# A change to a kernel

A Trainium2 kernel in Tile. Each change is traced through the code before it is run; then its result is given, and at the end why.

## The inputs

From the reference program:

~~~python
D_MODEL = 1024
BATCH = 1
SEQ = 512
DEPTH = 2
GROUP_W = D_MODEL // 2
HEAD_DIM = 64
N_HEADS = GROUP_W // HEAD_DIM
D_MIX = 3 * GROUP_W
NORM_EPS = 1e-6
DECAY_LORA = 64
ICL_LORA = 64
RWKV_IN = 3 * GROUP_W + DECAY_LORA + ICL_LORA
GN_EPS = 64e-5
CONV_W = 4
LRU_C = 8.0
Q_LORA = D_MODEL // 4
KV_LORA = D_MODEL // 8
QK_NOPE = 64
QK_ROPE = 32
V_DIM = HEAD_DIM
ROPE_BASE = 10000.0
Q_BLOCK = 128
SPLITS = (RWKV_IN, GROUP_W, GROUP_W, GROUP_W, Q_LORA, KV_LORA, QK_ROPE, GROUP_W)
D_IN = RWKV_IN + GROUP_W + GROUP_W + GROUP_W + Q_LORA + KV_LORA + QK_ROPE + GROUP_W
kernel_name = "hybrid_rwkv7_rglru_mla_heads"
~~~

The reference program's inputs, by name, type and shape:

~~~text
x: float32 [1, 512, 1024]
ln_g: float32 [2, 1024]
w_in: float32 [2, 1024, 4128]
rwkv_mu: float32 [2, 1664]
rwkv_w0: float32 [2, 512]
rwkv_w2: float32 [2, 64, 512]
rwkv_a0: float32 [2, 512]
rwkv_a2: float32 [2, 64, 512]
rwkv_k_k: float32 [2, 512]
rwkv_k_a: float32 [2, 512]
rwkv_r_k: float32 [2, 8, 64]
rwkv_lnx_g: float32 [2, 512]
rwkv_lnx_b: float32 [2, 512]
lru_conv_w: float32 [2, 4, 512]
lru_conv_b: float32 [2, 512]
lru_ga_w: float32 [2, 8, 64, 64]
lru_ga_b: float32 [2, 512]
lru_gx_w: float32 [2, 8, 64, 64]
lru_gx_b: float32 [2, 512]
lru_lam: float32 [2, 512]
lru_out_g: float32 [2, 512]
mla_q_norm_g: float32 [2, 256]
mla_w_uq: float32 [2, 256, 768]
mla_kv_norm_g: float32 [2, 128]
mla_w_ukv: float32 [2, 128, 1024]
mla_out_g: float32 [2, 512]
w_out: float32 [2, 1536, 1024]
final_g: float32 [1024]
~~~

## The kernel

This version passes the check below. Parts that the changes do not touch are left out, as marked.

~~~python
from contextlib import ExitStack
import concourse.bass as bass
import concourse.tile as tile
from concourse import mybir
from concourse._compat import with_exitstack
F32 = mybir.dt.float32
F32R = mybir.dt.float32r
BF16 = mybir.dt.bfloat16
I32 = mybir.dt.int32
AF = mybir.ActivationFunctionType
ALU = mybir.AluOpType
AX = mybir.AxisListType
PSUM = bass.MemoryType.PSUM
T = 512
D = 1024
DEPTH = 2
NH = 8
EPS = 1e-6
GN_EPS = 64e-5
LAT = 416
NEG = -1e30
EH = 0.6065306597126334
_VEC = [
    ("mu", 13), ("w0", 4), ("a0", 4), ("k_k", 4), ("k_a", 4), ("r_k", 4), ("lnx_g", 4), ("lnx_b", 4),
    ("cw", 16), ("cb", 4), ("ga_b", 4), ("gx_b", 4), ("lam", 4), ("out_g", 4), ("mla_g", 4), ("qn_g", 2), ("kvn_g", 1), ("ln_g", 8),
]
VO = {}
_o = 0
for _n, _c in _VEC:
    VO[_n] = _o
    _o += _c
NV = _o
_CST = [("ident", 128), ("amask", 128), ("cen", 128)]
CO = {}
_o = 0
for _n, _c in _CST:
    CO[_n] = (_o, _o + _c)
    _o += _c
NCST = _o
@with_exitstack
def body(ctx, tc, x, wc, wl, wo, w2a2, gagx, wuq, wukv, vec, ln_g, fin_g, cst, out, depth=DEPTH):
    nc = tc.nc
    V, A, G = nc.vector, nc.scalar, nc.gpsimd
    P1 = ctx.enter_context(tc.tile_pool(name="p1", bufs=1))
    SB = ctx.enter_context(tc.tile_pool(name="sb", bufs=1))
    PS = ctx.enter_context(tc.tile_pool(name="ps", bufs=1, space=PSUM))
    DR = ctx.enter_context(tc.tile_pool(name="dr", bufs=1, space=bass.MemoryType.DRAM))
    cnt = [0]
    QS, QH = "sssssussussu", "sssus,ssssu,uuu,u sssus,ssssu,uuu,u sssus,ssssu,uuu,u u,uuu,uu,uuuuuuuu"
    BN = (2, 2, 0, 0)
    ORD1 = "M0 L0 L1 C0 M1 C1 P0 L2 O0 M2 U1 O1 C2 U2 P1 L3 M3 C3 U0 P2 O2"
    ORD2 = "G0 U3 G1 P3 G2 Z0 Z1 O3 G3 X0 f4 Z2 f0 f1 J0 f2 J1 K0 f3 V0 K1 V1 f5 V2 V3"
    ORD3 = "B0 H0 H1 H2 H3 A3 H4 H5 H6 H7 N0 A2 B1 g0 g1 R0 t0 t6 t1 t2 t4 Y0 t5 t3 t7 T0 g2 g3 T1"
    LO = "0ig12uw3yvcm"
    Q1 = "aoooottttaaaooookvvqvkqvkqkqqqqq"
    WA, WB, WC, WD = 4, 2, 2, 5
    def tl(tag, shape, dt=F32, bufs=1):
        cnt[0] += 1
        return SB.tile(list(shape), dt, tag=tag, name=f"{tag}_{cnt[0]}", bufs=bufs)
    def g2(shape=(128, 512)):
        return tl("g2", shape, F32, bufs=11)
    def c2(shape=(128, 512), dt=F32):
        return tl("c2", shape, dt, bufs=7)
    def c4(shape, dt=F32):
        return tl("c4", shape, dt, bufs=10)
    def c8(shape):
        return tl("c8", shape, F32, bufs=1)
    def am(shape):
        return tl("am", shape, F32, bufs=2)
    def sm(shape):
        return tl("sm", shape, F32, bufs=24)
    def ps(shape=(128, 512)):
        cnt[0] += 1
        return PS.tile(list(shape), F32, tag="ps", name=f"ps_{cnt[0]}", bufs=2)
    def ck(shape=(128, 512)):
        cnt[0] += 1
        return PS.tile(list(shape), F32, tag="ck", name=f"ck_{cnt[0]}", bufs=2)
    def acc(shape=(128, 512)):
        cnt[0] += 1
        return PS.tile(list(shape), F32, tag="acc", name=f"acc_{cnt[0]}", bufs=4)
    def spill():
        cnt[0] += 1
        return DR.tile([128, 512], F32, name=f"dr_{cnt[0]}")
    last = [None]
    cur = [None]
    SETS = {"S": "sigmoid_and_others", "E": "natural_log_exp_and_others", "Q": "sqrt_and_others"}
    NOSYNC = mybir.DependencyInfo(mybir.DependencyClass.NoSync, mybir.DependencyReason.DATA)
    def chained(ins):
        ins = getattr(ins, "ins", ins)
        if last[0] is not None:
            tc.add_manual_dep(ins, last[0].name, NOSYNC, reason="table order")
        last[0] = ins
    PE = nc.tensor
    def act(out, in_, func, **kw):
        st = {AF.Sigmoid: "S", AF.Tanh: "S", AF.Sqrt: "Q"}.get(func, "E")
        if cur[0] != st:
            chained(A.preload_act_table_set(SETS[st]))
            cur[0] = st
        chained(A.activation(out=out, in_=in_, func=func, **kw))
    def copy(out, in_, **kw):
        i = A.activation(out=out, in_=in_, func=AF.Copy, **kw)
        return getattr(i, "ins", i)
    C = P1.tile([128, NCST], F32, name="C")
    xv = x.rearrange("(n p) d -> p n d", p=128)
    hsrc = {(tt, n): xv[:, tt, n * 512:(n + 1) * 512] for tt in range(4) for n in range(2)}
    h, hss, hg, xn = {}, {}, {}, {}
    def norm_gains(g):
        gb = c4([128, D])
        nc.sync.dma_start(out=gb, in_=g.partition_broadcast(128))
        return gb
    def x_load(tt):
        h[tt] = c4([128, D])
        for n in range(2):
            nc.sync.dma_start(out=h[tt][:, n * 512:(n + 1) * 512], in_=hsrc[tt, n])
    vecs = P1.tile([128, DEPTH, NV], F32, name="vecs")
    cmk = g2([128, 2, 128])
    raws, gb0 = {}, c4([128, D])
    def raw_weights(j, hf):
        raws[j, hf] = tl("wr", [128, 512], F32, bufs=3)
        nc.sync.dma_start(out=raws[j, hf], in_=wc[0, j, :, 4 * hf:4 * hf + 4, :].rearrange("p k c -> p (k c)"))
    loads = {
        "i": lambda: nc.sync.dma_start(out=C[:, 0:128], in_=cst[:, 0:128]),
        "v": lambda: nc.sync.dma_start(out=vecs, in_=vec),
        "c": lambda: nc.sync.dma_start(out=C[:, 128:NCST], in_=cst[:, 128:NCST]),
        "g": lambda: nc.sync.dma_start(out=gb0, in_=ln_g[0].partition_broadcast(128)),
        "m": lambda: nc.sync.dma_start(out=cmk, in_=cst[:, NCST + 1280:NCST + 1536].rearrange("p (a b) -> p a b", a=2)),
        "u": lambda: raw_weights(12, 0),
# ... lines 128 to 130 left out
    for t in LO:
        x_load(int(t)) if t.isdigit() else loads[t]()
    def cc(n):
        return C[:, CO[n][0]:CO[n][1]]
    ident, amask, cen = cc("ident"), cc("amask"), cc("cen")
    bones = P1.tile([128, 128], F32R, name="bones")
    cmask = P1.tile([128, 128], F32, name="cmask")
    ones2 = P1.tile([128, 2], F32, name="ones2")
    G.memset(ones2, 1.0)
    smask = P1.tile([128, 8, 64], F32, name="smask")
    G.memset(smask, 1.0)
    G.memset(smask[:, :, 0:1], 0.0)
    omu = P1.tile([128, DEPTH, 13], F32, name="omu")
    def rsqrt(ms, shape, tag=None):
        y, t = [tl(tag, shape, bufs=2) if tag else sm(shape) for _ in range(2)]
        V.tensor_scalar(out=y.bitcast(I32), in0=ms.bitcast(I32), scalar1=1, scalar2=None, op0=ALU.logical_shift_right)
        V.tensor_scalar(out=y.bitcast(I32), in0=y.bitcast(I32), scalar1=-1.0, scalar2=float(0x5F3759DF), op0=ALU.mult, op1=ALU.add)
        for _ in range(3):
            V.tensor_tensor(out=t, in0=y, in1=y, op=ALU.mult)
            V.scalar_tensor_tensor(out=t, in0=t, scalar=-0.5, in1=ms, op0=ALU.mult, op1=ALU.mult)
            V.scalar_tensor_tensor(out=y, in0=t, scalar=1.5, in1=y, op0=ALU.add, op1=ALU.mult)
        return y
    def f(ap):
        return ap.bitcast(F32)
    def split(src, H, L, eng_l=None):
        copy(H, src)
        return (eng_l or V).tensor_tensor(out=L, in0=src, in1=f(H), op=ALU.subtract)
    behind, hc = [], {}
    wn = [0]
    wmod = [4]
    def weights(src, n=512, raw=None):
        if raw is None:
            raw = tl("wr", [128, n], F32, bufs=3)
            nc.sync.dma_start(out=raw, in_=src)
        H = tl("wH", [128, n], F32R, bufs=4)
        L = tl("wL", [128, n], F32R, bufs=4)
        wn[0] += 1
        i = copy(H, raw)
        if behind:
            tc.add_manual_dep(i, behind.pop(0).name, NOSYNC, reason="issue order")
        (V if wn[0] % wmod[0] == 0 else G).tensor_tensor(out=L, in0=raw, in1=f(H), op=ALU.subtract)
        return H, L
    def mm3(o, a, b, start, stop):
        PE.matmul(o, a[0], b[0], start=start, stop=False)
        PE.matmul(o, a[0], b[1], start=False, stop=False)
        PE.matmul(o, a[1], b[0], start=False, stop=stop)
    def h_half(tt, n):
        if n == 0:
            hss[tt] = sm([128, 2])
        junk = g2()
        A.activation(out=junk, in_=h[tt][:, n * 512:(n + 1) * 512], func=AF.Square, scale=1.0 / 32.0, accum_out=hss[tt][:, n:n + 1])
    def h_rstd(tt):
        ms = sm([128, 1])
        V.scalar_tensor_tensor(out=ms, in0=hss[tt][:, 0:1], scalar=EPS, in1=hss[tt][:, 1:2], op0=ALU.add, op1=ALU.add)
        return rsqrt_ln(ms, [128, 1])
    def rsqrt_ln(ms, shape):
        y, t = sm(shape), sm(shape)
        act(y, ms, AF.Ln)
        act(y, y, AF.Exp, scale=-0.5)
        V.tensor_tensor(out=t, in0=y, in1=y, op=ALU.mult)
        V.scalar_tensor_tensor(out=t, in0=t, scalar=-0.5, in1=ms, op0=ALU.mult, op1=ALU.mult)
        V.scalar_tensor_tensor(out=y, in0=t, scalar=1.5, in1=y, op0=ALU.add, op1=ALU.mult)
        return y
    sp8 = P1.tile([128, DEPTH, 4], F32, name="sp8")
    nsp8 = P1.tile([128, DEPTH, 4], F32, name="nsp8")
# ... lines 196 to 198 left out
        V.scalar_tensor_tensor(out=l0, in0=lam, scalar=-1.0, in1=lam, op0=ALU.mult, op1=ALU.min)
        act(l1, l0, AF.Exp)
        V.tensor_scalar(out=l2, in0=l1, scalar1=2.0, scalar2=None, op0=ALU.add)
        V.reciprocal(out=l3, in_=l2)
        V.tensor_tensor(out=l1, in0=l1, in1=l3, op=ALU.mult)
        V.tensor_tensor(out=l2, in0=l1, in1=l1, op=ALU.mult)
        V.tensor_scalar(out=l3, in0=l2, scalar1=1.0 / 17.0, scalar2=1.0 / 15.0, op0=ALU.mult, op1=ALU.add)
# ... lines 206 to 208 left out
        V.tensor_tensor(out=l3, in0=l3, in1=l1, op=ALU.mult)
        V.tensor_scalar(out=l0, in0=lam, scalar1=-1.0, scalar2=0.0, op0=ALU.mult, op1=ALU.max)
        V.scalar_tensor_tensor(out=l0, in0=l3, scalar=2.0, in1=l0, op0=ALU.mult, op1=ALU.add)
        V.tensor_scalar(out=sp8, in0=l0, scalar1=8.0, scalar2=None, op0=ALU.mult)
        V.tensor_scalar(out=nsp8, in0=l0, scalar1=-8.0, scalar2=None, op0=ALU.mult)
    def norm_start(l, gb):
        xn[l] = (tl("xH", [128, 8, T], F32R), tl("xL", [128, 8, T], F32R), gb)
    def norm_gain(l, tt, n):
        hg[tt, n] = g2()
        (G, V)[n].tensor_tensor(out=hg[tt, n], in0=h[tt][:, n * 512:(n + 1) * 512], in1=xn[l][2][:, n * 512:(n + 1) * 512], op=ALU.mult)
    def norm_tile(l, tt):
# ... lines 220 to 222 left out
        for j in range(2):
            p = ps([128, 4, 128])
            if l == 0:
                s = slice(512 * j, 512 * j + 512)
                src = g2()
                V.scalar_tensor_tensor(out=src, in0=h[tt][:, s], scalar=rs, in1=gb[:, s], op0=ALU.mult, op1=ALU.mult)
            else:
                src = hg[tt, j]
                V.tensor_scalar(out=src, in0=src, scalar1=rs, scalar2=None, op0=ALU.mult)
            for k in range(4):
                PE.transpose(p[:, k, :], src[:, k * 128:(k + 1) * 128], ident)
            xh = xH[:, 4 * j:4 * j + 4, c]
            hc[tt] = copy(xh, p)
            i = V.tensor_tensor(out=xL[:, 4 * j:4 * j + 4, c], in0=p, in1=f(xh), op=ALU.subtract)
        return i
    ov = out.rearrange("(n p) d -> p n d", p=128)
    def final_tile(tt):
        rs = h_rstd(tt)
        for n in range(2):
            y = hg[tt, n]
            if n:
                V.tensor_scalar(out=y, in0=y, scalar1=rs, scalar2=None, op0=ALU.mult)
            else:
                copy(y, y, scale=rs)
            (nc.sync, nc.scalar)[n].dma_start(out=ov[:, tt, n * 512:(n + 1) * 512], in_=y)
    def one_layer(l):
        def vc(n, j):
            o = VO[n] + j
            return vecs[:, l, o:o + 1]
        xH, xL, _ = xn[l]
        def xk(k):
            return xH[:, k, :], xL[:, k, :]
        def proj(j, halves=False):
            if halves:
                o = acc()
                W = [weights(wc[l, j, :, 4 * hf:4 * hf + 4, :].rearrange("p k c -> p (k c)"), raw=raws.pop((j, hf), None)) for hf in range(2)]
# ... lines 259 to 269 left out
        def proj_parts(j):
            o = acc()
            def part(hf):
                H, L = weights(wc[l, j, :, 4 * hf:4 * hf + 4, :].rearrange("p k c -> p (k c)"))
                for k in range(4):
                    s = slice(k * 128, (k + 1) * 128)
                    kk = 4 * hf + k
                    mm3(o, (H[:, s], L[:, s]), xk(kk), kk == 0, kk == 7)
            return o, [lambda: part(0), lambda: part(1)]
        def gate_raw(j, o=None):
            o = o or proj(j)
            z = g2()
            copy(z, o)
            return z
        def silu(z):
            s = g2()
            act(s, z, AF.Sigmoid)
            G.tensor_tensor(out=z, in0=z, in1=s, op=ALU.mult)
            return z
        def gate(j, o=None):
            return silu(gate_raw(j, o))
        def token_sums(sq):
            o = ck([128, 8])
            for tt in range(4):
                PE.matmul(o[:, 2 * tt:2 * tt + 2], sq[:, tt * 128:(tt + 1) * 128], ones2, start=True, stop=True)
            return o
        def mix_rstd(s, root=rsqrt):
            ms = sm([128, 8])
            V.tensor_scalar(out=ms, in0=s, scalar1=1.0 / 512.0, scalar2=EPS, op0=ALU.mult, op1=ALU.add)
            return root(ms, [128, 8])
        def ysplit(y, eng=None):
            t = c4([128, 2, T], F32R)
            split(y, t[:, 0, :], t[:, 1, :], eng or V)
            return t
        def out_steps(m, y):
            W, os = {}, {}
            def step(n, tt, k):
                if tt == 0 and k == 0:
                    W[n] = [weights(wo[l, m, n, :, i, :]) for i in range(4)]
                if k == 0:
                    os[n, tt] = tl("hp", [128, 512], bufs=3), acc()
                    nc.sync.dma_start(out=os[n, tt][0], in_=hsrc[tt, n])
                hp, o = os[n, tt]
# ... lines 313 to 320 left out
        def out_parts(m, y, rs):
            os = {}
            def part(n, k):
                if k == 0:
                    for tt in range(4):
                        os[tt] = tl("hp", [128, 512], bufs=3), acc()
                        nc.sync.dma_start(out=os[tt][0], in_=hsrc[tt, n])
                W = weights(wo[l, m, n, :, k, :])
                for tt in range(4):
                    c = slice(tt * 128, (tt + 1) * 128)
                    mm3(os[tt][1], (y[k][:, 0, c], y[k][:, 1, c]), W, k == 0, k == 3)
                for tt in range(4) if k == 3 else ():
                    hp, o = os[tt]
                    V.scalar_tensor_tensor(out=hp, in0=o, scalar=rs[:, 2 * tt:2 * tt + 1], in1=hp, op0=ALU.mult, op1=ALU.add)
# ... lines 335 to 338 left out
        def out_proj(m, y, rs, final):
            if final:
                if l + 1 < depth:
                    norm_start(l + 1, norm_gains(ln_g[l + 1]))
                else:
                    xn[depth] = (None, None, norm_gains(fin_g))
            for n in range(2):
                hps, os = {}, {}
                def start(tt):
                    hps[tt] = tl("hp", [128, 512], bufs=3)
                    nc.sync.dma_start(out=hps[tt], in_=hsrc[tt, n])
                    os[tt] = acc()
                def mm(tt, k, W):
                    c = slice(tt * 128, (tt + 1) * 128)
                    mm3(os[tt], (y[k][:, 0, c], y[k][:, 1, c]), W, k == 0, k == 3)
                def finish(tt):
                    o, hp = os[tt], hps[tt]
                    if final and n == 0:
                        h[tt] = c4([128, D])
                    hv = h[tt][:, n * 512:(n + 1) * 512] if final else hp
                    if rs is None:
                        V.tensor_tensor(out=hv, in0=o, in1=hp, op=ALU.add)
                    else:
                        V.scalar_tensor_tensor(out=hv, in0=o, scalar=rs[:, 2 * tt:2 * tt + 1], in1=hp, op0=ALU.mult, op1=ALU.add)
                    if not final or l + 1 < depth:
# ... lines 364 to 366 left out
                    if final:
                        h_half(tt, n)
                        norm_gain(l + 1, tt, n)
                        if n == 1:
                            norm_tile(l + 1, tt) if l + 1 < depth else final_tile(tt)
                if final and n == 1:
                    W = [weights(wo[l, m, n, :, k, :]) for k in range(4)]
# ... lines 374 to 378 left out
                else:
                    for tt in range(4):
                        start(tt)
                    for k in range(4):
                        W = weights(wo[l, m, n, :, k, :])
                        for tt in range(4):
                            mm(tt, k, W)
                        if k == 1 and callable(rs):
                            rs = rs()
                    for tt in range(4):
                        finish(tt)
        wmod[0] = WD
        def mixed(j, halves=False):
            o = proj(j, halves)
            pd = tl("hp", [128, T + 1], bufs=3)
            G.memset(pd[:, 0:1], 0.0)
            copy(pd[:, 1:T + 1], o, scale=vc("mu", j))
            m = g2()
            V.scalar_tensor_tensor(out=m, in0=o, scalar=omu[:, l, j:j + 1], in1=pd[:, 0:T], op0=ALU.mult, op1=ALU.add)
            return m
        w2, wa, wlo = c4([128, 2, T], F32R), c4([128, 2, T], F32R), c4([128, 2, T], F32R)
        lo, hi = slice(0, 64), slice(64, 128)
        for i, rr in enumerate((lo, hi)):
            wf = g2()
            nc.sync.dma_start(out=wf, in_=w2a2[l, i])
            copy(w2[:, i, :], wf)
            G.tensor_tensor(out=wlo[:, i, :], in0=wf, in1=f(w2[:, i, :]), op=ALU.subtract)
        m = mixed(12, True)
        act(m[lo], m[lo], AF.Tanh)
        for i, (rr, ro) in enumerate(((lo, hi), (hi, lo))):
            split(m[rr], wa[rr, i, :], wa[ro, i, :])
        AM = [am([128, 32, 128]) for _ in range(2)]
        UV = tl("UV", [128, 4, 8, 128])
        PC = tl("PC", [128, 4, 8], bufs=2)
        BT, AR, bonus = [], [], []
        def head_sums(s):
            H, L = c2(dt=F32R), c2(dt=F32R)
            split(s, H, L)
            o = ps()
            PE.matmul(o, bones, H, start=True, stop=False)
            PE.matmul(o, bones, L, start=False, stop=True)
            return o
        def ch8(ap):
            return ap.rearrange("p (c s) -> p c s", c=8)
        def ch42(ap, par):
            return ap.rearrange("p (c e s) -> p c e s", c=4, e=2)[:, :, par, :]
        sig, mix = {}, {}
        def low_rank(p):
            c = slice(p * 128, (p + 1) * 128)
            for i, (n, rr) in enumerate((("w0", lo), ("a0", hi))):
                o = ps()
                PE.matmul(o, w2[:, i, c], wa[:, i, :], start=True, stop=False)
                PE.matmul(o, wlo[:, i, c], wa[:, i, :], start=False, stop=True)
                s = g2()
                act(s, o, AF.Sigmoid, bias=vc(n, p))
                sig[n, p] = s
        def mixes(p):
            mix[p] = mixed(p, p == 0), mixed(4 + p), mixed(8 + p)
        def chain(p):
# ... lines 438 to 443 left out
            Q = cl
            act(Q, cl, AF.Exp, scale=EH)
            sq = c2()
            A.activation(out=sq, in_=k, func=AF.Square, scale=vc("k_k", p))
            o = head_sums(sq)
            V.tensor_scalar(out=sq, in0=o, scalar1=1e-24, scalar2=None, op0=ALU.max)
            y, t = g2(), c2()
            act(y, sq, AF.Ln, scale=65536.0)
            act(y, y, AF.Exp, scale=-0.5)
            V.tensor_tensor(out=t, in0=y, in1=y, op=ALU.mult)
            V.scalar_tensor_tensor(out=t, in0=t, scalar=-32768.0, in1=sq, op0=ALU.mult, op1=ALU.mult)
            V.scalar_tensor_tensor(out=y, in0=t, scalar=1.5, in1=y, op0=ALU.add, op1=ALU.mult)
            kk = y
            V.scalar_tensor_tensor(out=kk, in0=k, scalar=vc("k_k", p), in1=y, op0=ALU.mult, op1=ALU.mult)
            ar = c4([128, 2, T])
            V.scalar_tensor_tensor(out=ch8(ar[:, 0, :]), in0=ch8(kk), scalar=-256.0, in1=pw[:, :, 0:64], op0=ALU.mult, op1=ALU.mult)
            b = kk
            V.scalar_tensor_tensor(out=b, in0=kk, scalar=256.0, in1=a, op0=ALU.mult, op1=ALU.mult)
            V.tensor_scalar(out=a, in0=a, scalar1=1.0, scalar2=vc("k_a", p), op0=ALU.subtract, op1=ALU.mult)
            V.scalar_tensor_tensor(out=k, in0=a, scalar=1.0, in1=k, op0=ALU.add, op1=ALU.mult)
            G.tensor_tensor(out=ch8(ar[:, 1, :]), in0=ch8(r), in1=pw[:, :, 1:65], op=ALU.mult)
            copy(PC[:, p, :], pw[:, :, 64])
            bk = c4([128, 8, 2, 64])
            for par in range(2):
                G.tensor_tensor(out=bk[:, par::2, par, :], in0=ch42(b, par), in1=ch42(Q, par), op=ALU.mult)
                G.tensor_tensor(out=bk[:, par::2, 1 - par, :], in0=ch42(k, par), in1=ch42(Q, par), op=ALU.mult)
            AR.append(ar)
            mix[p] += (bk,)
        def bonus_term(p):
            r, k, v, _ = mix[p]
            bo = r
            V.scalar_tensor_tensor(out=bo, in0=r, scalar=vc("r_k", p), in1=k, op0=ALU.mult, op1=ALU.mult)
            o = head_sums(bo)
            V.tensor_tensor(out=bo, in0=o, in1=v, op=ALU.mult)
            A.activation(out=bo, in_=bo, func=AF.Identity, bias=vc("lnx_b", p))
            bd = spill()
            nc.sync.dma_start(out=bd, in_=bo)
            bonus.append(bd)
        def products(p):
            ar, bk = AR[p], mix[p][3]
            for par in range(2):
                os = ps([128, 4, 128]), ck([128, 4, 128])
                for cp in range(4):
                    for e in range(2):
                        rr = slice(e * 64, (e + 1) * 64)
                        ch = 2 * cp + par
                        PE.matmul(os[e][:, cp, :].rearrange("p (x s) -> p x s", x=2), bk[rr, ch, :, :].rearrange("p x s -> p (x s)"),
                                  ar[rr, :, ch * 64:(ch + 1) * 64], start=True, stop=True)
                for e in range(2):
                    V.tensor_tensor(out=AM[par][:, p * 8 + e * 4:p * 8 + e * 4 + 4, :], in0=os[e],
                                    in1=amask.unsqueeze(1).to_broadcast([128, 4, 128]), op=ALU.mult)
            bt = c4([128, 8, 128])
            for j in range(2):
                o = ps()
                for i in range(4):
                    PE.transpose(o[:, i * 128:(i + 1) * 128], bk[:, 4 * j + i, :, :].rearrange("p x s -> p (x s)"), ident)
                copy(bt[:, 4 * j:4 * j + 4, :].rearrange("p a b -> p (a b)"), o)
            BT.append(bt)
        def values(p):
            v = mix[p][2]
            o = ps([128, 4, 128])
            for cp in range(4):
                PE.matmul(o[64:128, cp, :], v[:, (2 * cp) * 64:(2 * cp + 1) * 64], cen, start=True, stop=True)
                PE.matmul(o[0:64, cp, :], v[:, (2 * cp + 1) * 64:(2 * cp + 2) * 64], cen, start=True, stop=True)
            copy(UV[64:128, p, 0::2, :], o[64:128])
            copy(UV[0:64, p, 1::2, :], o[0:64])
        gza = []
        steps = {"L": low_rank, "M": mixes, "C": chain, "O": bonus_term, "P": products, "U": values}
        def run(order):
            for s in order.split():
                steps[s[0]](int(s[1]))
        run(ORD1)
        if l == 0:
            decay_rates()
        wmod[0] = WA
        gza = []
        def gate_a(p):
            z = gate(13 + p)
            zd = spill()
            nc.sync.dma_start(out=zd, in_=z)
            gza.append(zd)
        steps["G"] = gate_a
        gz = []
        steps["Z"] = lambda j: gz.append(gate(21 + j))
        yb = []
        stb = {}
        gw = tl("w2", [128, 2, 4, 64])
        nc.sync.dma_start(out=gw, in_=gagx[l])
        st = {}
        def lru_a(*js, o=None):
            for j in js:
                o = o or proj(17 + j)
                ub = g2([128, T + 3])
                G.memset(ub[:, 0:3], 0.0)
                copy(ub[:, 3:], o)
                xc = g2()
                A.activation(out=xc, in_=o, func=AF.Identity, scale=vc("cw", 12 + j), bias=vc("cb", j))
                for t in range(3):
                    V.scalar_tensor_tensor(out=xc, in0=ub[:, t:t + T], scalar=vc("cw", 4 * t + j), in1=xc, op0=ALU.mult, op1=ALU.add)
                gt = []
                for w in range(2):
                    o = ps()
                    for e in range(2):
                        hr = slice(64 * e, 64 * e + 64)
                        PE.matmul(o[hr, :], gw[hr, w, j, :], xc[hr, :], start=True, stop=True)
                    s = g2()
                    act(s, o, AF.Sigmoid, bias=vc("gx_b" if w else "ga_b", j))
                    gt.append(s)
                G.tensor_tensor(out=gt[1], in0=gt[1], in1=xc, op=ALU.mult)
                th = g2()
                act(th, gt[0], AF.Tanh, scale=sp8[:, l, j:j + 1])
                st[j] = (gt[0], gt[1], th)
                o = None
        def lru_b(*js):
            for j in js:
                a, bx, th = st[j]
                act(a, a, AF.Exp, scale=nsp8[:, l, j:j + 1])
                a2 = g2()
                G.tensor_tensor(out=a2, in0=a, in1=a, op=ALU.mult)
                V.scalar_tensor_tensor(out=a2, in0=a2, scalar=1.0, in1=th, op0=ALU.add, op1=ALU.mult)
                V.tensor_scalar(out=a2, in0=a2, scalar1=1.0e-34, scalar2=None, op0=ALU.max)
                st[j] += (a2,)
            for j in js:
                a, bx, th, a2 = st[j]
                act(a2, a2, AF.Sqrt)
                G.tensor_tensor(out=bx, in0=bx, in1=a2, op=ALU.mult)
                hs = th
                V.tensor_tensor_scan(out=hs, data0=a, data1=bx, initial=0.0, op0=ALU.mult, op1=ALU.add)
                sq = a2
                if j == 0:
                    stb[0] = tl("sqn", [128, T])
                    A.activation(out=stb[0], in_=hs, func=AF.Square)
                else:
                    A.activation(out=sq, in_=hs, func=AF.Square)
                    G.tensor_tensor(out=stb[0], in0=stb[0], in1=sq, op=ALU.add)
                V.scalar_tensor_tensor(out=hs, in0=hs, scalar=vc("out_g", j), in1=gz[j], op0=ALU.mult, op1=ALU.mult)
                yb.append(hs)
        inv = {}
        def substitute():
            X = c4([128, 32, 32])
            for q in range(4):
                par, blk = q // 2, q % 2
                rows = slice(32 * q, 32 * q + 32)
                V.transpose(out=X[rows].rearrange("p t s -> p (t s)"), in_=AM[par][rows, :, blk * 32:(blk + 1) * 32].rearrange("p s t -> p t s"))
            tm = tl("xt", [128, 240])
            for k in range(1, 31):
                n = 31 - k
                tv = tm[:, 0:n * k].rearrange("p (t s) -> p t s", t=n)
                V.tensor_tensor(out=tv, in0=X[:, k + 1:32, k:k + 1].to_broadcast([128, n, k]),
                                in1=X[:, k:k + 1, 0:k].to_broadcast([128, n, k]), op=ALU.mult)
                V.tensor_tensor(out=X[:, k + 1:32, 0:k], in0=X[:, k + 1:32, 0:k], in1=tv, op=ALU.add)
            V.memset(X.rearrange("p t s -> p (t s)")[:, 0:1024:33], 1.0)
            X1 = inv["X1"] = c4([128, 32, 32])
            V.transpose(out=X1.rearrange("p s y -> p (s y)"), in_=X.rearrange("p t s -> p s t"))
            TT = inv["T"] = c8([128, 32, 64])
            for q in range(4):
                par, blk = q // 2, q % 2
                rows = slice(32 * q, 32 * q + 32)
                if blk == 1:
                    G.memset(TT[rows, :, 0:32], 0.0)
                V.transpose(out=TT[rows, :, blk * 32:(blk + 1) * 32].rearrange("p s t -> p t s"), in_=X[rows].rearrange("p t s -> p (t s)"))
        def corner_left(hf):
            go = ck([128, 16, 32])
            for i in range(16):
                for par in range(2):
                    r0 = slice(64 * par, 64 * par + 32)
                    r1 = slice(64 * par + 32, 64 * par + 64)
                    sy = 16 * hf + i
                    PE.matmul(go[r1, i, :], AM[par][r0, sy, 32:64], inv["X1"][r0, :, sy], start=True, stop=True)
            gs = inv[hf] = c2([128, 16, 32])
            for par in range(2):
                r1 = slice(64 * par + 32, 64 * par + 64)
                copy(gs[r1], go[r1])
        def corner_right(hf):
            xo, TT = ck([128, 16, 32]), inv["T"]
            for i in range(16):
                for par in range(2):
                    r0 = slice(64 * par, 64 * par + 32)
                    r1 = slice(64 * par + 32, 64 * par + 64)
                    PE.matmul(xo[r0, i, :], inv[hf][r1, i, :], TT[r1, 16 * hf + i, 32:64], start=True, stop=True)
            for par in range(2):
                r0 = slice(64 * par, 64 * par + 32)
                copy(TT[r0, 16 * hf:16 * hf + 16, 32:64], xo[r0])
        R0 = []
        def a_values(p):
            wmod[0] = WB
            if p == 0:
                R0.extend(c4([128, 4, 4, 64]) for _ in range(2))
            o = ck([128, 8, 64])
            for e in range(2):
                for cp in range(4):
                    for par in range(2):
                        kr_ = slice(64 * (1 - par), 64 * (1 - par) + 64)
                        ur = slice(64 * par, 64 * par + 64)
                        PE.matmul(o[ur, e * 4 + cp, :], AM[par][kr_, p * 8 + e * 4 + cp, 0:64], UV[kr_, p, 2 * cp + par, e * 64:(e + 1) * 64],
                                  start=True, stop=True)
            for e in range(2):
                copy(R0[e][:, p, :, :], o[:, 4 * e:4 * e + 4, :])
        PX = {}
        def fill(n):
            if n % 2 == 0:
                PX[n // 2] = proj_parts((24, 17, 18)[n // 2])
            PX[n // 2][1][n % 2]()
            if n == 1:
                gz.append(gate(24, PX[0][0]))
            elif n % 2:
                lru_a(n // 2 - 1, o=PX[n // 2][0])
        steps.update({"X": lambda _: substitute(), "J": corner_left, "K": corner_right, "V": a_values, "f": fill})
        yts = []
        vr = tl("vr", [128, 4, 4, 2])
        S = [None] * 8
        def chunk(ch):
            cp, par = ch // 2, ch % 2
            ur = slice(64 * par, 64 * par + 64)
            rt = None
            if ch:
                rt = c2([128, 2, 4, 64])
                uo = [ck([128, 4, 64]) for _ in range(2)]
                for p in range(4):
                    for e in range(2):
                        hr = slice(64 * e, 64 * e + 64)
                        PE.matmul(uo[e][ur, p, :], AR[p][hr, 0, ch * 64:(ch + 1) * 64], S[ch][hr, p, :], start=True, stop=True)
                for e in range(2):
                    V.tensor_tensor(out=rt[ur, e, :, :], in0=uo[e][ur, :, :], in1=R0[e][ur, :, cp, :], op=ALU.add)
            to = ck([128, 2, 4, 64])
            for e in range(2):
                for p in range(4):
                    r = rt[ur, e, p, :] if ch else R0[e][ur, p, cp, :]
                    PE.matmul(to[ur, e, p, :], inv["T"][ur, p * 8 + e * 4 + cp, :], r, start=True, stop=True)
            copy(UV[ur, :, ch, 0:64], to[ur, 0])
            V.tensor_copy(out=UV[ur, :, ch, 64:128], in_=to[ur, 1])
            if ch < 7:
                so = ck([128, 4, 64])
                for p in range(4):
                    for e in range(2):
                        hr = slice(64 * e, 64 * e + 64)
                        hc = slice(e * 64, (e + 1) * 64)
                        PE.matmul(so[hr, p, :], BT[p][:, ch, hc], UV[:, p, ch, hc], start=True, stop=True)
                sn = S[ch + 1] = tl("S", [128, 4, 64], bufs=3)
                pc = PC[:, :, ch:ch + 1].to_broadcast([128, 4, 64])
                if ch:
                    V.tensor_tensor(out=sn, in0=so, in1=S[ch], op=ALU.add)
                    V.tensor_tensor(out=sn, in0=sn, in1=pc, op=ALU.mult)
                else:
                    V.tensor_tensor(out=sn, in0=so, in1=pc, op=ALU.mult)
            if par == 0:
                return
            yt = c2([128, 4, 2, 64])
            sq = c2([128, 4, 2, 64])
            yo = [ck([128, 4, 64]) for _ in range(2)]
            for p in range(4):
                for e, q in ((0, 0), (1, 1), (0, 1), (1, 0)):
                    hr, uq, c = slice(64 * e, 64 * e + 64), slice(64 * q, 64 * q + 64), 2 * cp + q
                    if c:
                        PE.matmul(yo[e][uq, p, :], AR[p][hr, 1, c * 64:(c + 1) * 64], S[c][hr, p, :], start=p == 0, stop=False)
            for e in range(2):
                hc = slice(e * 64, (e + 1) * 64)
                for p in range(4):
                    for q in range(2):
                        uq, c = slice(64 * q, 64 * q + 64), 2 * cp + q
                        PE.matmul(yo[e][uq, p, :], AM[q][:, p * 8 + e * 4 + cp, 64:128], UV[:, p, c, hc], start=c == 0 and p == 0, stop=p == 3)
            for e in range(2):
                V.tensor_copy(out=yt[:, :, e, :], in_=yo[e])
# ... lines 707 to 709 left out
        def group_norm():
            V.tensor_scalar(out=vr, in0=vr, scalar1=1.0 / 64.0, scalar2=GN_EPS, op0=ALU.mult, op1=ALU.add)
            rs = rsqrt(vr, [128, 4, 4, 2], "vr2")
            for cp in range(4):
                V.tensor_tensor(out=yts[cp], in0=yts[cp], in1=rs[:, cp].unsqueeze(3).to_broadcast([128, 4, 2, 64]), op=ALU.mult)
        lat, ln_t, gzc = {}, {}, []
        misc = {}
        def lat_products(kk):
            wmod[0] = WC
            if kk == 0:
                lat.update((tt, acc([128, LAT])) for tt in range(4))
                ktab = misc["k"] = tl("xt", [128, 2, 4, 32])
                nc.sync.dma_start(out=ktab, in_=cst[:, NCST + 1024:NCST + 1280].rearrange("p (e n c) -> p e n c", e=2, n=4))
            W = weights(wl[l, :, kk, :], LAT)
            for tt in range(4):
                c = slice(tt * 128, (tt + 1) * 128)
                mm3(lat[tt], (xH[:, kk, c], xL[:, kk, c]), W, kk == 0, kk == 7)
        def latents(part):
            if part == 0:
                for tt in range(4):
                    ln_t[tt] = g2([128, 448])
                    copy(ln_t[tt][:, 0:LAT], lat[tt])
                return
            kcos, ksin = misc["k"][:, 0], misc["k"][:, 1]
# ... lines 734 to 742 left out
            for tt in range(4):
                q = ln_t[tt]
                V.tensor_scalar(out=q[:, 0:256], in0=q[:, 0:256], scalar1=rl[:, tt, 0:1], scalar2=None, op0=ALU.mult)
                V.tensor_scalar(out=q[:, 256:384], in0=q[:, 256:384], scalar1=rl[:, tt, 1:2], scalar2=None, op0=ALU.mult)
                a, b = tl("ro", [128, 32], bufs=4), tl("ro", [128, 32], bufs=4)
                V.tensor_tensor(out=a, in0=q[:, 384:416], in1=kcos[:, tt, :], op=ALU.mult)
                for d in range(2):
# ... lines 750 to 752 left out
        def b_sums(_):
            misc["rsb"] = mix_rstd(token_sums(stb[0]))
        def b_split(_):
            yb[:] = [ysplit(y) for y in yb]
# ... lines 757 to 760 left out
        rsb = misc["rsb"]
        qtab = c4([128, 2, T])
        nc.sync.dma_start(out=qtab, in_=cst[:, NCST:NCST + 1024].rearrange("p (e t) -> p e t", e=2))
        latT = {}
        def lat_step(s):
            p = ps()
            if s == 3:
                for tt in range(4):
                    PE.transpose(p[0:64, tt * 128:(tt + 1) * 128], ln_t[tt][:, 384:448], ident)
                latT[3] = p
                return
            for tt in range(4):
                PE.transpose(p[:, tt * 128:(tt + 1) * 128], ln_t[tt][:, s * 128:(s + 1) * 128], ident)
            H, L = (lambda t: (t[:, 0, :], t[:, 1, :]))(c4([128, 2, T], F32R))
            gv = vc("qn_g", s) if s < 2 else vc("kvn_g", 0)
            copy(H, p, scale=gv)
            V.scalar_tensor_tensor(out=L, in0=p, scalar=gv, in1=f(H), op0=ALU.mult, op1=ALU.subtract)
            latT[s] = H, L
        ya = []
        def ya_step(p):
            bo, zz = g2(), g2()
            nc.sync.dma_start(out=bo, in_=bonus[p])
            nc.sync.dma_start(out=zz, in_=gza[p])
            G.tensor_tensor(out=bo, in0=bo, in1=zz, op=ALU.mult)
            o = ps()
            for cp in range(4):
                PE.transpose(o[:, cp * 128:(cp + 1) * 128], yts[cp][:, p, :, :].rearrange("p a b -> p (a b)"), ident)
            V.scalar_tensor_tensor(out=zz, in0=o, scalar=vc("lnx_g", p), in1=zz, op0=ALU.mult, op1=ALU.mult)
            V.tensor_tensor(out=zz, in0=zz, in1=bo, op=ALU.add)
            ya.append(ysplit(zz))
        op1 = out_parts(1, yb, rsb)
        WW = {}
        seqs = {"t": [lambda s=s: lat_step(s) for s in range(4)], "a": [lambda p=p: ya_step(p) for p in range(4)], "o": op1}
        K2 = am([128, 4, 2, T])
        def key_step(p):
# ... lines 796 to 799 left out
            s = slice(p * 128, (p + 1) * 128)
            mm3(o, (WK[0][:, s], WK[1][:, s]), latT[2], True, True)
            copy(K2[0:64, p, 0, :], o[0:64, :])
            copy(K2[64:128, p, 1, :], o[64:128, :])
            if p == 0:
                copy(K2[64:128, 0, 0, :], kr[0:64, :])
                copy(K2[0:64, 0, 1, :], kr[0:64, :])
            else:
                V.tensor_copy(out=K2[64:128, p, 0, :], in_=K2[64:128, 0, 0, :])
                V.tensor_copy(out=K2[0:64, p, 1, :], in_=K2[0:64, 0, 1, :])
        uvt = tl("UV", [128, 2, 2048])
        Vt = uvt[:, 0, :].rearrange("p (t h i) -> p t h i", t=4, h=8)
        PT = uvt[:, 1, :].rearrange("p (k t) -> p k t", k=4)
        def value_step(tt):
            if tt == 0:
                WW["v"] = weights(wukv[l, :, 512:1024])
            WV = WW["v"]
            c = slice(tt * 128, (tt + 1) * 128)
            o = ps()
            mm3(o, (latT[2][0][:, c], latT[2][1][:, c]), WV, True, True)
            copy(Vt[:, tt, :, :].rearrange("p h i -> p (h i)"), o)
        qT = am([128, 8, T])
        def query_step(h):
            hh, i = h // 4, h % 4
            if i == 0:
                WW["q"] = [weights(wuq[l, hh, :, k, :]) for k in range(2)]
            WQ = WW["q"]
            o = acc()
            s = slice(i * 128, (i + 1) * 128)
            for k in range(2):
                mm3(o, (WQ[k][0][:, s], WQ[k][1][:, s]), latT[k], k == 0, k == 1)
            V.tensor_tensor(out=qT[:, h, :], in0=o, in1=qtab[:, i % 2, :], op=ALU.mult)
# ... lines 832 to 838 left out
        def score_steps(p):
            if p % 2:
                big = c8([128, 4, T])
                pb = [c2()] + [big[:, i, :] for i in range(4)]
            else:
                pb = [c2() for _ in range(5)]
            P = {}
# ... lines 846 to 850 left out
            def step(e, qt):
                n, i = (qt + 1) * 128, 4 * e + qt
                hd = 2 * p + e
                o = acc()
                PE.matmul(o[:, 0:n], qT[:, hd, qt * 128:n], K2[:, p, e, 0:n], start=True, stop=True)
                V.tensor_tensor(out=o[:, qt * 128:n], in0=o[:, qt * 128:n], in1=cmask, op=ALU.add)
                V.tensor_reduce(out=nm[:, i:i + 1], in_=o[:, 0:n], axis=AX.X, op=ALU.max, negate=True)
                pm = P[e, qt]
                act(pm[:, 0:n], o[:, 0:n], AF.Exp, bias=nm[:, i:i + 1], accum_out=su[:, i:i + 1])
                rc = sm([128, 1])
                V.reciprocal(out=rc, in_=su[:, i:i + 1])
                V.tensor_scalar(out=pm[:, 0:n], in0=pm[:, 0:n], scalar1=rc, scalar2=None, op0=ALU.mult)
            return [lambda e=e, qt=qt: step(e, qt) for qt in range(4) for e in range(2)]
        def heads(p, fill):
            ot = ck()
            for kt in range(4):
                n = (4 - kt) * 128
                pts = []
                for e in range(2):
                    o = ps()
                    for qt in range(kt, 4):
                        PE.transpose(o[:, (qt - kt) * 128:(qt - kt + 1) * 128], Pm[p][e, qt][:, kt * 128:(kt + 1) * 128], ident)
                    pt = PT[:, 2 * (kt % 2) + e, :]
                    copy(pt[:, 0:n], o[:, 0:n])
                    pts.append(pt)
                fill[kt]()
                for e in range(2):
                    PE.matmul(ot[e * 64:(e + 1) * 64, kt * 128:T], Vt[:, kt, 2 * p + e, :], pts[e][:, 0:n], start=(kt == 0), stop=(kt == 3))
            if p == 0:
                A.activation(out=stc, in_=ot, func=AF.Square)
            else:
                sq = g2()
                A.activation(out=sq, in_=ot, func=AF.Square)
# ... lines 884 to 889 left out
        def emit(s):
            for t in s:
                q = ahead if t == "s" else units
                if q:
                    q.pop(0)()
# ... lines 895 to 901 left out
        emit("u" * 32)
        out_proj(2, [ysplit(y) for y in yc], lambda: mix_rstd(token_sums(stc), rsqrt_ln), True)
    norm_start(0, gb0)
    for tt in range(4):
# ... lines 906 to 916 left out
def _constants():
# ... lines 918 to 925 left out
    cmask = np.where(p[None, :] <= p[:, None], 0.0, NEG).astype(f32)
    inv = (f32(10000.0) ** (-np.arange(16, dtype=f32) * f32(2.0) / f32(32.0))).astype(f32)
    ang = np.arange(T, dtype=f32)[:, None] * inv[None, :]
    cos, sin = np.cos(ang).astype(f32), np.sin(ang).astype(f32)
    c2, s2 = np.concatenate([cos, cos], 1), np.concatenate([-sin, sin], 1)
# ... lines 931 to 942 left out
def _layout(i):
# ... lines 944 to 946 left out
    L = DEPTH
# ... lines 948 to 956 left out
    for h in range(8):
        n, r = np.arange(64), np.arange(64, 96)
        sw = np.concatenate([r[16:], r[:16]])
        o = np.concatenate([n, r, sw]) if h % 2 == 0 else np.concatenate([r, sw, n])
        hc.append(uq[:, :, :, h, :][..., o])
    uq = np.stack(hc, axis=3).reshape(L, 2, 128, 2, 4, 128).transpose(0, 3, 2, 1, 4, 5).reshape(L, 2, 128, 2, 512)
    ukv = i["mla_w_ukv"].reshape(L, 128, 8, 128)
    ukv = np.concatenate([ukv[..., :64].reshape(L, 128, 512), ukv[..., 64:].reshape(L, 128, 512)], axis=2)
    def ch(a, n):
        return a.reshape(L, n, 128).transpose(2, 0, 1)
# ... lines 967 to 979 left out
_ORDER = ["x", "wc", "wl", "wo", "w2a2", "gagx", "wuq", "wukv", "vec", "ln_g", "fin_g", "cst"]
def kernel(**inputs):
    import numpy as _np
    import concourse.bacc as _bacc
    import concourse.tile as _tile
    from concourse import mybir as _mybir
    from concourse.bass_utils import run_bass_kernel_spmd as _run
# ... lines 987 to 989 left out
    for name in _ORDER:
        a = lay[name]
        arrays[f"in_{name}_dram"] = a
        args.append(nc.dram_tensor(f"in_{name}_dram", a.shape, _mybir.dt.from_np(a.dtype), kind="ExternalInput").ap())
    args.append(nc.dram_tensor("out_0_dram", (T, D), F32, kind="ExternalOutput").ap())
# ... lines 995 to 999 left out
~~~

## The check

Each version is built for the chip and then run in the instruction-level simulator with its race detector on. The run must end, and the outputs must be finite and agree with the reference within bounds. A version can fail by a data race, a semaphore race, a deadlock, NaN or inf, wrong values, a read of memory that it has not written, or a refusal by the build. The simulator fills memory that was never written with NaN and refuses most reads of bytes that still belong to an earlier tile. Tile gives a tile its slot at its first write; tiles of one tag take their slots in the order in which the code first writes them, while other ready work may be reordered; a deadlock over slots is found when the kernel is built. The race detector takes semaphore waits and drains, with what follows from them, as order. Queue order serves between TensorE's matmuls and transposes, except in the row-tile case below; on another engine it does not order a compute instruction's write after an earlier compute instruction's read, whatever the distance. It also counts as data races, when nothing orders them, two engines on one PSUM bank and 32-partition quadrant, reads included; two matmuls from different row tiles of one tiling mode into one bank and quadrant; and two Pool instructions in which different Q7 cores both read or both write the same 16 partitions, the cores being counted from each operand's start partition. A wait on an engine's compute instruction covers its earlier compute instructions. Most reads of SBUF or PSUM bytes last written under another tensor's name are refused, padding included.

## Change 1, to the kernel above

~~~diff
--- before.py
+++ after.py
@@ -72,9 +72,19 @@
     def ps(shape=(128, 512)):
         cnt[0] += 1
         return PS.tile(list(shape), F32, tag="ps", name=f"ps_{cnt[0]}", bufs=2)
+    cks = PS.tile([128, 2, 512], F32, tag="ck", name="ck", bufs=1)
+    ckn = [0]
     def ck(shape=(128, 512)):
-        cnt[0] += 1
-        return PS.tile(list(shape), F32, tag="ck", name=f"ck_{cnt[0]}", bufs=2)
+        ckn[0] += 1
+        n = 1
+        for s in shape[1:]:
+            n *= s
+        o = cks[:, ckn[0] % 2, 0:n]
+        if len(shape) == 3:
+            return o.rearrange("p (a b) -> p a b", a=shape[1])
+        if len(shape) == 4:
+            return o.rearrange("p (a b c) -> p a b c", a=shape[1], b=shape[2])
+        return o
     def acc(shape=(128, 512)):
         cnt[0] += 1
         return PS.tile(list(shape), F32, tag="acc", name=f"acc_{cnt[0]}", bufs=4)
@@ -492,6 +502,13 @@
                 for e in range(2):
                     V.tensor_tensor(out=AM[par][:, p * 8 + e * 4:p * 8 + e * 4 + 4, :], in0=os[e],
                                     in1=amask.unsqueeze(1).to_broadcast([128, 4, 128]), op=ALU.mult)
+                if p == 2 and par == 0:
+                    inv["D"] = c4([128, 32, 32])
+                for d in () if p < 2 else (0, 1, 2) if p == 2 else (3,):
+                    for blk in range(2):
+                        q = 2 * par + blk
+                        rows = slice(32 * q, 32 * q + 32)
+                        copy(inv["D"][rows, :, 8 * d:8 * d + 8].rearrange("p t s -> p s t"), AM[par][rows, 8 * d:8 * d + 8, blk * 32:(blk + 1) * 32])
             bt = c4([128, 8, 128])
             for j in range(2):
                 o = ps()
@@ -508,6 +525,7 @@
             copy(UV[64:128, p, 0::2, :], o[64:128])
             copy(UV[0:64, p, 1::2, :], o[0:64])
         gza = []
+        inv = {}
         steps = {"L": low_rank, "M": mixes, "C": chain, "O": bonus_term, "P": products, "U": values}
         def run(order):
             for s in order.split():
@@ -578,30 +596,29 @@
                     G.tensor_tensor(out=stb[0], in0=stb[0], in1=sq, op=ALU.add)
                 V.scalar_tensor_tensor(out=hs, in0=hs, scalar=vc("out_g", j), in1=gz[j], op0=ALU.mult, op1=ALU.mult)
                 yb.append(hs)
-        inv = {}
         def substitute():
-            X = c4([128, 32, 32])
-            for q in range(4):
-                par, blk = q // 2, q % 2
-                rows = slice(32 * q, 32 * q + 32)
-                V.transpose(out=X[rows].rearrange("p t s -> p (t s)"), in_=AM[par][rows, :, blk * 32:(blk + 1) * 32].rearrange("p s t -> p t s"))
+            X, X0 = cks.rearrange("p a (t s) -> p (a t) s", s=32), c4([128, 32, 32])
+            TT = inv["T"] = c8([128, 32, 64])
+            for q in (1, 3):
+                G.memset(TT[32 * q:32 * q + 32, :, 0:32], 0.0)
+            V.transpose(out=X0.rearrange("p t s -> p (t s)"), in_=inv["D"].rearrange("p t s -> p (t s)"))
+            V.tensor_copy(out=X, in_=X0)
             tm = tl("xt", [128, 240])
             for k in range(1, 31):
                 n = 31 - k
                 tv = tm[:, 0:n * k].rearrange("p (t s) -> p t s", t=n)
-                V.tensor_tensor(out=tv, in0=X[:, k + 1:32, k:k + 1].to_broadcast([128, n, k]),
+                V.tensor_tensor(out=tv, in0=X0[:, k + 1:32, k:k + 1].to_broadcast([128, n, k]),
                                 in1=X[:, k:k + 1, 0:k].to_broadcast([128, n, k]), op=ALU.mult)
                 V.tensor_tensor(out=X[:, k + 1:32, 0:k], in0=X[:, k + 1:32, 0:k], in1=tv, op=ALU.add)
             V.memset(X.rearrange("p t s -> p (t s)")[:, 0:1024:33], 1.0)
             X1 = inv["X1"] = c4([128, 32, 32])
             V.transpose(out=X1.rearrange("p s y -> p (s y)"), in_=X.rearrange("p t s -> p s t"))
-            TT = inv["T"] = c8([128, 32, 64])
+            TD = inv["TD"] = c4([128, 32, 32])
+            V.transpose(out=TD.rearrange("p s t -> p t s"), in_=X.rearrange("p t s -> p (t s)"))
             for q in range(4):
-                par, blk = q // 2, q % 2
                 rows = slice(32 * q, 32 * q + 32)
-                if blk == 1:
-                    G.memset(TT[rows, :, 0:32], 0.0)
-                V.transpose(out=TT[rows, :, blk * 32:(blk + 1) * 32].rearrange("p s t -> p t s"), in_=X[rows].rearrange("p t s -> p (t s)"))
+                blk = q % 2
+                V.tensor_copy(out=TT[rows, :, blk * 32:(blk + 1) * 32], in_=TD[rows])
         def corner_left(hf):
             go = ck([128, 16, 32])
             for i in range(16):
@@ -620,7 +637,7 @@
                 for par in range(2):
                     r0 = slice(64 * par, 64 * par + 32)
                     r1 = slice(64 * par + 32, 64 * par + 64)
-                    PE.matmul(xo[r0, i, :], inv[hf][r1, i, :], TT[r1, 16 * hf + i, 32:64], start=True, stop=True)
+                    PE.matmul(xo[r0, i, :], inv[hf][r1, i, :], inv["TD"][r1, 16 * hf + i, :], start=True, stop=True)
             for par in range(2):
                 r0 = slice(64 * par, 64 * par + 32)
                 copy(TT[r0, 16 * hf:16 * hf + 16, 32:64], xo[r0])
~~~

### Trace

1. Hunks, in order.
   - `ck()`: the `bufs=2` tag becomes one PSUM tile `cks` [128,2,512] F32. Each call returns a view of bank `ckn % 2`.
   - `products`: new `inv["D"]` (c4, 4 KiB), filled by ScalarE copies at p=2 and p=3.
   - `inv = {}` moves above `steps`.
   - `substitute`: X becomes a view of both `cks` banks. X0 and TD are new c4 tiles, and TT (c8) and its Pool memsets move first.
   - `corner_right`: the moving operand is now `inv["TD"]` instead of TT.

2. PSUM total: ps 2 + cks 2 (4096 bytes) + acc 4 = 8 banks, as before. A view of [128,n] with n ≤ 512 stays in one bank. Shapes of rank 2, 3 and 4 are all handled: `[128,8]`, `[128,16,32]`, `[128,2,4,64]`.

3. Does fixed rotation overwrite a view that is still live? Slots formerly went to whichever tile was free; now program order decides.
   - `products`: one view per par, read by the `V.tensor_tensor` in the same pass.
   - `chunk`, ch=3: uo[0] a, uo[1] b, both read into rt; `to` a, read into UV; `so` b, read into sn; yo[0] a, yo[1] b, read by `V.tensor_copy(out=yt...)`. Each bank's reader is written before the bank's next writer. ch=0 uses only `to` and `so`, and even chunks return before yo.
   - J0 a, J1 b, K0 a, V0 b, K1 a, V1 b: each copies out within its own step.
   - `heads`: `ot` lives across `fill[kt]()`. The fillers use acc (score `step`, and `step` of `out_steps`). The allocation of `o` in `key_step` is left out, so nothing is concluded from it. The printed lines show no conflict.

4. Are accesses through one tensor still ordered? The Trainium skill's PSUM page says any two engines on one bank × quadrant collide, reads included. Tile serializes same-bank pairs of two engines within a tensor, so ScalarE and VectorE readers gate the next TensorE writer of that bank.
   Between TensorE writes only queue order is given, and row tiles need more. uo[0] (rows 0–63) and uo[1] (rows 64–127) sit in different banks. `to` follows uo[0] in its bank but waits on the VectorE add that read it. J0 writes quadrants 1 and 3 and K0 writes 0 and 2, with K0 needing J0's copies. V0 after J1 in bank b waits on J1's ScalarE copies. yo[e] takes row tile 64e alone, then full-height matmuls, as before. Every other pair that changes row tile within one bank and quadrant has an intervening reader that is waited for.

5. Written bits: nothing in `cks` relies on VectorE seeding. Matmuls after X use `start=True`, in `heads` `start=(kt == 0)`, or, in yo, `start=p == 0` on each 64-partition half and bank. That clears both quadrants, so later p overwrite. X's VectorE writes do not touch the bits.

6. D's contents. `AM[par]` slot is p*8+e*4+cp, so d is p. At p=2, d=0,1,2 are copied after P0, P1 and this pass's own writes; at p=3, d=3. With par 0/1 and blk 0/1, q=0..3 covers all rows, so all 128×1024 elements are written before X0. The out view [32,8,32] is `p s t`, and in is [32,8,32]. Thus D[row,t,s] = AM[par][row,s,32·blk+t], the element order that the old transpose read. ORD1 has P2 and ORD2 has P3 before X0.

7. The transposes. The old ones worked per quadrant, the new one on 128 partitions. VectorE transposes independent 32×32 blocks, and the old X1 line already did so over 128 partitions. X0 equals the old X. TD is the old TT block for every quadrant, then `V.tensor_copy` places it by blk.

8. Is X0's column k still valid in the loop? Iteration k updates columns 0:k of rows above k. Column k is first changed at iteration k+1: k=1 changes column 0, k=2 changes columns 0 and 1, and k=30 changes row 31, columns 0..29. So X0[:,k+1:32,k] equals X's column at that time. Row k, columns 0:k, is read from the updated X. Products tv have n·k ≤ 240 (15·16), which fits tm.

9. Operand legality. tv has X0 in SBUF and X in PSUM; the update has X in PSUM and tv in SBUF. One PSUM tensor input each satisfies the VectorE limit. Writes are fp32. X crosses the bank edge at t=16, contiguous because 16·32 = 512; the skill's advanced-details page allows one instruction to read several PSUM banks. It does not state the multi-bank write case, but neither does it limit VectorE to one bank, as the PSUM page does a matmul. The diagonal memset has 32 elements at step 33, the last at 1023.

10. c4 slots, ten. Before P2: w2, wa and wlo end with L3, leaving ar0–3, bt0, bt1, bk2, bk3 = 8. P2: D makes 9, bt2 makes 10, then bk2 leaves. P3: bt3 makes 10, then bk3 leaves: 9. X0 makes 10. X1 takes D's slot once X0 is written; TD takes X0's slot after the last tv. Earlier peaks are also within ten: C2 reaches 9 and P1 reaches 10.

11. Can R0 deadlock? At V0, AR 4 + BT 4 + TD + X1. X1 ends with J1, so R0[0] enters. R0[1] needs TD, whose last reader is K1, written after V0. K1's matmuls need inv[1] (J1), TD, and bank a, last read by K0's copies; V0 occupies bank b. They need nothing from R0. They are ready work and may pass the blocked ScalarE copy, TD is released, and R0[1] gets its slot. V1 then uses bank b after V0's copies. No cycle forms, though the parity matters: had K1 shared V0's bank, it would have closed one.

12. TT: odd quadrants get 0:32 from the memset and 32:64 from TD; even quadrants get 0:32 from TD and 32:64 from `corner_right`. All bytes read by `to` are written. The two Pool memsets touch different partitions. Reading TD[r1] in `corner_right` gives the same values as TT[r1,:,32:64], r1 being the odd quadrants.

13. Remaining: `inv` exists before `run(ORD1)`, and a fresh one is made per layer. `copy` adds no table-chain dependency. c8 has no other user between `substitute` and `score_steps`.

14. Weighing: no certain fault was found. The riskiest accesses are TD's slot against R0[1], closed by K1's independence and its bank `ckn % 2`, and X across two banks, closed by `cks` being one contiguous tile with one PSUM input per instruction. The left-out lines of `key_step` and `heads` leave some doubt. The forecast is a pass.

Verdict before the run: it passes the check (chance of passing: 77 in 100).

### Result

The version deadlocked.

~~~text
DeadlockException: Deadlock detected!
Tile hp_550_3079 (needed by I-3081, InstDMACopy from kernel.py::337) is waiting for a slot of tag 'hp' of pool 'sb' (bufs=3); all of that tag's slots are held by hp_544_3070, hp_546_3073, hp_548_3076.
Tile c4_376_1917 (needed by I-1935, InstActivation from kernel.py::111) is waiting for a slot of tag 'c4' of pool 'sb' (bufs=10); all of that tag's slots are held by c4_109_513, c4_145_674, c4_149_708, c4_199_917, c4_204_962, c4_245_1136, c4_251_1194, c4_287_1378, c4_336_1645, c4_375_1916.
Tile g2_510_2940 (needed by I-2941, InstActivation from kernel.py::109) is waiting for a slot of tag 'g2' of pool 'sb' (bufs=11); all of that tag's slots are held by g2_374_1914, g2_386_2025, g2_414_2330, g2_441_2601, g2_451_2664, g2_460_2707, g2_498_2893, g2_499_2895, g2_500_2897, g2_501_2899, g2_509_2938.
Tile wH_596_3254 (needed by I-3256, InstActivation from kernel.py::111) is waiting for a slot of tag 'wH' of pool 'sb' (bufs=4); all of that tag's slots are held by wH_553_3084, wH_556_3102, wH_559_3120, wH_562_3138.
Tile wr_604_3306 (needed by I-3307, InstDMACopy from kernel.py::174) is waiting for a slot of tag 'wr' of pool 'sb' (bufs=3); all of that tag's slots are held by wr_595_3252, wr_598_3270, wr_601_3288.
If the tiles on a line above must be live at the same time, raise bufs= for their tag or give some of them another tag.
  line 1012, in kernel: with _tile.TileContext(nc) as tc:
~~~

## Trying a fix

The `c4` line decides. Counting calls through `ORD2`, `c4_375` and `c4_376` are `R0[0]` and `R0[1]`; `c4_336` is `TD`. The other eight holders are the four `ar` and four `bt` tiles. I-1935, V0's second copy, needs `TD`'s slot, but `corner_right` now reads `inv["TD"]`, and K1 is written after V0. Step 11 let K1 pass the blocked copy. The deadlock shows that it does not; likely the ordering through the single tile `cks` holds it behind V0's read, although their banks differ. The `hp`, `g2`, `wH` and `wr` waits are later work. The repair must end `TD` before V0. The odd-quadrant `TD` blocks are already in `TT[:, :, 32:64]`, so reading them there, as before, frees the slot without reordering or extra space.

~~~diff
--- before.py
+++ after.py
@@ -638,5 +638,5 @@
                     r0 = slice(64 * par, 64 * par + 32)
                     r1 = slice(64 * par + 32, 64 * par + 64)
-                    PE.matmul(xo[r0, i, :], inv[hf][r1, i, :], inv["TD"][r1, 16 * hf + i, :], start=True, stop=True)
+                    PE.matmul(xo[r0, i, :], inv[hf][r1, i, :], TT[r1, 16 * hf + i, 32:64], start=True, stop=True)
             for par in range(2):
                 r0 = slice(64 * par, 64 * par + 32)
~~~

`TD` now ends with its four copies into `TT`, and `X1` with J1, both written before V0. Then `R0` needs two slots beside eight `ar` and `bt` tiles: ten of ten. The matmuls read odd quadrants while `corner_right` copies write even ones, so values and order match the older kernel. The remaining risk is a fault the deadlock hid: VectorE accesses of `X` across two banks, or a `ck` use in left-out lines. A pass is more likely than not. Chance of passing: 77 in 100.

The patched version passed the check.

The run confirms that ending `TD` before V0 removes the deadlock. It does not show what held K1 back, and the patched version was not run on a chip. The patch cures the fault for the check. It gives up the direct read of `TD`, so `corner_right` again waits for the copies into `TT`. The try's "must end `TD` before V0" holds for this order, `bufs=10` and these tiles in `c4`, but the read of `TT` is not the only way to do it: by the same count, writing K1 before V0 in `ORD2` would also end `TD` before `R0`. That was not tried. Naming `c4_336` as `TD` rests partly on left-out lines of `proj`, which the try did not say.

## Why change 1 failed

The rule that decides is that a tile keeps its slot until its last accessor, and that a tag is safe without relying on reordering only if its live tiles in written order fit `bufs`. The first part comes from Tile's release rule, and the deadlock shows the second was not met by overtaking. Before the change, X and X1 were the only `c4` tiles of the substitution, both finished before V0, and K1 read TT, which lives in `c8`.

On a chip. The build stops while the instructions are being ordered, so no program exists and nothing reaches a chip.

The trace in hindsight. Step 11 went wrong. It found the exact hazard, that `R0[1]` needs TD, "whose last reader is K1, written after V0". It then closed it with "They are ready work and may pass the blocked ScalarE copy, TD is released".

That assumed two things unchecked: that distinct banks of the new single tile `cks` leave K1 independent of V0's copy, and that the scheduler would in fact hoist K1. An unchecked reordering was treated as a guaranteed one.

The printed counts gave the warning: 8 + 1 + 2 = 11 live tiles in written order against `bufs=10`.

Step 14 repeats the error by resting on "K1's independence and its bank `ckn % 2`". Step 12 noted that TD and TT give K1 the same values, but not that the choice lengthens TD's life; the patched version reads TT there. Step 10's counts hold on recounting.

To carry over. When a change makes a later step read a pooled tile, recount that tag's live tiles in written order at each new first write. If the count exceeds `bufs`, do not close it by assuming that the last reader will be scheduled ahead.
